# A change to a kernel

A Trainium2 kernel in Tile for eight cores. Each change is traced through the code before it is run; then its result is given, and at the end why.

## The inputs

From the reference program:

~~~python
D_MODEL = 1024
BATCH = 1
SEQ = 512
DEPTH = 1
CONV_CH = 512
CONV_K = 3
N_HEADS = 8
HEAD_DIM = 64
N_KV = 2
HPG = N_HEADS // N_KV
ATTN_W = N_HEADS * HEAD_DIM
KV_W = N_KV * HEAD_DIM
MIX_W = CONV_CH + ATTN_W
CMP_BLOCK = 32
CMP_STRIDE = 16
CMP_HIDDEN = 256
SEL_BLOCK = 64
SEL_TOP = 16
WINDOW = 512
Q_BLOCK = 64
N_GATES = 3 * N_HEADS
PEER_HEADS = 8
PEER_NKEYS = 128
PEER_EXPERTS = PEER_NKEYS * PEER_NKEYS
PEER_DKEY = 256
PEER_TOPK = 16
PEER_CHUNK = 128
EPS = 1e-6
NEG_INF = -1e30
FORCE = 1e4
COL_SIZES = [CONV_CH, CONV_CH, CONV_CH, ATTN_W, KV_W, KV_W, KV_W, KV_W, KV_W, KV_W, N_GATES]
IN_COLS = sum(COL_SIZES)
SPLIT_POINTS = list(np.cumsum(COL_SIZES)[:-1])
kernel_name = "hybrid_conv_nsa_peer_layer"
_drawn_inputs = setup_float32
def setup_float32(seed: int = 0) -> dict:
    key = jax.random.key(0)
    ks = jax.random.split(key, 20)
    f32 = jnp.float32
    nrm = lambda k, shape, sc: jax.random.normal(k, shape, f32) * sc
    L = DEPTH
    return {
        "x": nrm(ks[0], (BATCH, SEQ, D_MODEL), 1.0),
        "ln1": 1.0 + nrm(ks[1], (L, D_MODEL), 0.02),
        "w_in": nrm(ks[2], (L, D_MODEL, IN_COLS), D_MODEL ** -0.5),
        "conv_w": nrm(ks[3], (L, CONV_K, CONV_CH), CONV_K ** -0.5),
        "cmp_pos_k": nrm(ks[4], (L, CMP_BLOCK, HEAD_DIM), 0.1),
        "cmp_pos_v": nrm(ks[5], (L, CMP_BLOCK, HEAD_DIM), 0.1),
        "cmp_k_w1": nrm(ks[6], (L, CMP_BLOCK * HEAD_DIM, CMP_HIDDEN), (CMP_BLOCK * HEAD_DIM) ** -0.5),
        "cmp_k_w2": nrm(ks[7], (L, CMP_HIDDEN, HEAD_DIM), CMP_HIDDEN ** -0.5),
        "cmp_v_w1": nrm(ks[8], (L, CMP_BLOCK * HEAD_DIM, CMP_HIDDEN), (CMP_BLOCK * HEAD_DIM) ** -0.5),
        "cmp_v_w2": nrm(ks[9], (L, CMP_HIDDEN, HEAD_DIM), CMP_HIDDEN ** -0.5),
        "gn_conv": 1.0 + nrm(ks[10], (L, CONV_CH), 0.02),
        "gn_attn": 1.0 + nrm(ks[11], (L, ATTN_W), 0.02),
        "w_out": nrm(ks[12], (L, MIX_W, D_MODEL), MIX_W ** -0.5),
        "ln2": 1.0 + nrm(ks[13], (L, D_MODEL), 0.02),
        "peer_wq": nrm(ks[14], (L, D_MODEL, PEER_HEADS * PEER_DKEY), D_MODEL ** -0.5),
        "peer_subkeys": nrm(ks[15], (L, PEER_HEADS, 2, PEER_NKEYS, PEER_DKEY // 2), (PEER_DKEY // 2) ** -0.5),
        "peer_u": nrm(ks[16], (L, PEER_EXPERTS, D_MODEL), D_MODEL ** -0.5),
        "peer_v": nrm(ks[17], (L, PEER_EXPERTS, D_MODEL), 0.5),
        "ln_f": 1.0 + nrm(ks[18], (D_MODEL,), 0.02),
    }
def setup_float32(seed=0):
    import zlib
    import numpy as np
    out = dict(_drawn_inputs(seed))
    spreads = {}
    factors = {'cmp_pos_k': 2.694, 'ln_f': 2.903}
    for name, (base, spread) in spreads.items():
        noise = np.random.default_rng([zlib.crc32(name.encode()), seed]).standard_normal(out[name].shape)
        drawn = base * np.exp(spread * noise) if base else spread * noise
        out[name] = __import__('jax').numpy.asarray(drawn.astype(out[name].dtype))
    for name, factor in factors.items():
        out[name] = (out[name] * factor).astype(out[name].dtype)
    return out
def setup_inputs():
    return {k: jnp.asarray(v).astype(jnp.bfloat16) for k, v in setup_float32(0).items()}
~~~

## The kernel

This version passes the check below. Parts that the changes do not touch are left out, as marked.

~~~python
import concourse.tile as tile
import concourse.bass as bass
from concourse import mybir
BF = mybir.dt.bfloat16
F32 = mybir.dt.float32
I32 = mybir.dt.int32
U32 = mybir.dt.uint32
AF = mybir.ActivationFunctionType
ALU = mybir.AluOpType
AX = mybir.AxisListType
RG = [list(range(8))]
NEG = -1e30
EPS = 1e-6
GRP = [("kc", 0), ("vc", 64), ("q", 128), ("ch", 192), ("ks", 256), ("cb", 320),
       ("kw", 384), ("cc", 448), ("vs", 512), ("vw", 576)]
def input_shard_spec():
    s8 = ("core_a", "core_b", "hbm")
    return {
        "conv_w": (None, None, s8),
        "peer_wq": (None, None, s8),
        "peer_subkeys": (None, s8, None, None, None),
        "peer_u": (None, s8, None),
        "peer_v": (None, s8, None),
    }
def bc(ap, dim, n):
    a = ap.unsqueeze(dim)
    shp = list(a.shape)
    shp[dim] = n
    return a.to_broadcast(shp)
def kernel(tc, ins, outs):
    nc = tc.nc
    V, S, G, T, SY = nc.vector, nc.scalar, nc.gpsimd, nc.tensor, nc.sync
# ... lines 33 to 43 stand in the diff
    ms_cm = tc.manual_schedule(engines={ET.PE, ET.Activation, ET.DVE, ET.Pool, ET.SP})
    ms_cm.__enter__()
    sb_cm = tc.sbuf_pool(name="sb", bufs=1)
    sb = sb_cm.__enter__()
    ps_cm = tc.psum_pool(name="ps", bufs=1)
    ps = ps_cm.__enter__()
    def pa(shape, dt, name):
        return ps.tile(shape, dt, name=name, tag="pa", bufs=2)
    def pu(shape, dt, name):
        return ps.tile(shape, dt, name=name, tag="pu", bufs=2)
    def pc(shape, dt, name):
        return ps.tile(shape, dt, name=name, tag="pc", bufs=2)
    bigB = sb.tile([128, 8192], BF, name="bigB", tag="B")
    x = bigB[:, 0:4096].rearrange("p (i d) -> p i d", i=4)
    xT = bigB[:, 4096:8192].rearrange("p (k t) -> p k t", k=8)
    ln1r = sb.tile([1, 1024], BF, name="ln1r")
    for i in range(4):
# ... lines 61 to 67 stand in the diff
    src = {"q": 1536 + pid * 64, "ch": pid * 64, "cb": 512 + pid * 64, "cc": 1024 + pid * 64,
           "kc": 2048 + grp * 64, "vc": 2176 + grp * 64, "ks": 2304 + grp * 64,
           "vs": 2432 + grp * 64, "kw": 2560 + grp * 64, "vw": 2688 + grp * 64}
    posn = sb.tile([32, 2, 64], BF, name="posn")
    for n_, (nm, o) in enumerate(GRP):
        SY.dma_start(out=w[:, :, o:o + 64], in_=wi[:, :, bass.ds(src[nm], 64)])
        if n_ == 1:
            for b, pn in enumerate(["cmp_pos_k", "cmp_pos_v"]):
                SY.dma_start(out=posn[:, b, :], in_=ins[pn][0])
    SY.dma_start(out=w[:, :, 640:643], in_=wi[:, :, bass.ds(2816 + pid * 3, 3)])
    w2 = sb.tile([128, 2, 2, 64], BF, name="w2")
    for b, (wn, w2n) in enumerate([("cmp_k_w1", "cmp_k_w2"), ("cmp_v_w1", "cmp_v_w2")]):
        for hf in range(2):
            SY.dma_start(out=w1[b * 64:(b + 1) * 64, hf * 16:hf * 16 + 16],
                         in_=ins[wn][0, hf * 1024:hf * 1024 + 1024].rearrange("(l d) h -> d l h", d=64))
        SY.dma_start(out=w2[:, b], in_=ins[w2n][0].rearrange("(m p) d -> p m d", p=128))
    cw = sb.tile([128, 3], BF, name="cw")
    SY.dma_start(out=cw[64:128, :], in_=ins["conv_w"][0].rearrange("k c -> c k"))
    gnT = sb.tile([128, 8], BF, name="gnT")
    SY.dma_start(out=gnT[0:64, :], in_=ins["gn_attn"][0].rearrange("(r p) -> p r", p=64))
    SY.dma_start(out=gnT[64:128, :], in_=ins["gn_conv"][0].rearrange("(r p) -> p r", p=64))
    ln2T = sb.tile([128, 8], BF, name="ln2T")
    SY.dma_start(out=ln2T[:], in_=ins["ln2"][0].rearrange("(k p) -> p k", p=128))
    xo = sb.tile([64, 1024], BF, name="xo")
    SY.dma_start(out=xo[:], in_=ins["x"][0, bass.ds(pid * 64, 64), :])
    wo = sb.tile([128, 8, 1024], BF, name="wo", tag="C")
# ... lines 94 to 106 stand in the diff
    vcA = sb.tile([31, 65], BF, name="vcA")
    V.memset(vcA[:], 1.0)
    nmb = sb.tile([128, 2, 4, 65], BF, name="nmb")
    V.memset(nmb[:], 0.0)
    blk1 = sb.tile([128, 128], BF, name="blk1")
    V.memset(blk1[:], 0.0)
    V.memset(blk1[0:64, 0:64], 1.0)
    V.memset(blk1[64:128, 64:128], 1.0)
    zer = sb.tile([128, 128], F32, name="zer")
    V.memset(zer[:], 0.0)
    qTs = [sb.tile([65, 512], BF, name=f"qT{b}") for b in range(2)]
# ... lines 118 to 125 stand in the diff
    lnp = [pa([128, 512], F32, f"lnp{hf}") for hf in range(2)]
    for hf in range(2):
# ... lines 128 to 135 stand in the diff
    xn = [sb.tile([128, 1024], BF, name=f"xn{i}", tag="us", bufs=4) for i in range(4)]
    def square(i):
        if i != 2:
            S.activation(xn[i][:], x[:, i, :], AF.Square, accum_out=ss[:, i:i + 1])
        else:
            V.scalar_tensor_tensor(out=xn[i][:], in0=x[:, i, :], scalar=1.0, in1=x[:, i, :], op0=ALU.mult, op1=ALU.mult, accum_out=ss[:, i:i + 1])
    def rstd(i):
# ... lines 143 to 174 stand in the diff
    V.tensor_copy(posT[:], ppos[:])
    cmsk = sb.tile([128, 128], BF, name="cmsk")
    G.affine_select(out=cmsk[:], in_=zer[:], pattern=[[-1, 128]], compare_op=ALU.is_ge, fill=NEG, base=0, channel_multiplier=1)
    cmskT = sb.tile([128, 128], BF, name="cmskT")
    G.affine_select(out=cmskT[:], in_=zer[:], pattern=[[1, 128]], compare_op=ALU.is_ge, fill=NEG, base=0, channel_multiplier=-1)
    bmsk = sb.tile([128, 4, 31], BF, name="bmsk")
    G.affine_select(out=bmsk[:], in_=zer[:, 0:124].rearrange("p (i n) -> p i n", i=4), pattern=[[128, 4], [-16, 31]], compare_op=ALU.is_ge, fill=NEG, base=-31, channel_multiplier=1)
    hasc = sb.tile([128, 4], F32, name="hasc")
    G.affine_select(out=hasc[:], in_=onesf[:, 0:4], pattern=[[128, 4]], compare_op=ALU.is_ge, fill=0.0, base=-31, channel_multiplier=1)
    def proj(base):
        p = pa([128, 512], F32, "pp")
        for k in range(8):
            T.matmul(p[:], lhsT=w[:, k, base:base + 128], rhs=xT[:, k, :], start=k == 0, stop=k == 7)
        return p
    H = slice(64, 128)
    p = proj(0)
    bk = sb.tile([128, 32, 31], BF, name="bk", tag="bk")
    win = p[:].rearrange("p (n l) -> p l n", l=16)
    for jh in range(2):
        V.tensor_tensor(out=bk[:, jh * 16:jh * 16 + 16, :], in0=win[:, :, jh:jh + 31], in1=bc(posT[:, jh * 16:jh * 16 + 16], 2, 31), op=ALU.add)
    ch = sb.tile([128, 512], F32, name="ch", tag="ch")
    cb = sb.tile([128, 512], F32, name="cb", tag="cb")
    z = sb.tile([128, 514], F32, name="z", tag="z")
    yv = sb.tile([128, 512], F32, name="yv", tag="yv")
    cwf = sb.tile([128, 3], F32, name="cwf")
    mixT = sb.tile([128, 512], BF, name="mixT", tag="mixT")
    G.memset(z[H, 0:2], 0.0)
    G.tensor_copy(cwf[H, :], cw[H, :])
    p = proj(128)
    V.tensor_scalar(out=qTs[0][0:64, :], in0=p[0:64, :], scalar1=0.125, scalar2=None, op0=ALU.mult)
    S.copy(ch[H, :], p[H, :])
    G.tensor_copy(qTs[1][0:64, :], qTs[0][0:64, :])
# ... lines 207 to 219 stand in the diff
            T.transpose(pn[:, i * 128:(i + 1) * 128], nmb[:, b, i, :], idb[:])
        V.tensor_copy(qTs[b][64:65, :], pn[64:65, :])
    PT = {}
    def sexp(b):
        PTb = sb.tile([128, 4, 512], BF, name="PT", tag="Gs", bufs=2)
        for j in range(4):
            n = 512 - j * 128
            st = (pa if j % 2 else pu)([128, 512], F32, "st")
            T.matmul(st[:, 0:n], lhsT=kTs[b][:, j * 128:(j + 1) * 128], rhs=qTs[b][:, j * 128:512], start=True, stop=False)
# ... lines 229 to 252 stand in the diff
    def hidden(b):
        ph = pc([128, 2, 31], F32, f"ph{b}")
        R_ = slice(b * 64, b * 64 + 64)
        for m in range(2):
            for l in range(32):
                T.matmul(ph[:, m, :], lhsT=w1[R_, l, m * 128:(m + 1) * 128], rhs=bk[R_, l, :], start=l == 0, stop=l == 31)
        phf = ph[:].rearrange("p m n -> p (m n)")
        S.activation(hy[:, b], phf, AF.Square, scale=0.21145928)
        V.tensor_copy(hx[:, b], phf)
        V.scalar_tensor_tensor(out=hy[:, b], in0=hy[:, b], scalar=1.0, in1=hx[:, b], op0=ALU.add, op1=ALU.mult)
# ... lines 263 to 277 stand in the diff
        T.matmul(psc[:, i, :], lhsT=qTs[0][0:64, i * 128:(i + 1) * 128], rhs=kcT[:], start=False, stop=i == 3)
    nmc = sb.tile([128, 4], F32, name="nmc")
    V.tensor_reduce(out=nmc[:], in_=psc[:], axis=AX.X, op=ALU.max, negate=True)
    ec = sb.tile([128, 4, 31], F32, name="ec")
# ... lines 282 to 305 stand in the diff
    pcT = sb.tile([31, 4, 128], BF, name="pcT")
    V.tensor_copy(pcT[:], ptc[:])
# ... lines 308 to 343 stand in the diff
    mg = sb.tile([128, 8, 64], F32, name="mg", tag="lnb")
    V.tensor_tensor(out=mg[:], in0=mixR[:], in1=bc(gn32[:], 2, 64), op=ALU.mult)
    pss = pc([128, 64], F32, "pss")
    for r in range(8):
        T.matmul(pss[:], lhsT=blk1[:], rhs=sq[:, r, :], start=r == 0, stop=r == 7)
    rmx = sb.tile([128, 64], F32, name="rmx")
    V.tensor_scalar(out=rmx[:], in0=pss[:], scalar1=1.0 / 512, scalar2=EPS, op0=ALU.mult, op1=ALU.add)
    S.activation(rmx[:], rmx[:], AF.Ln)
# ... lines 352 to 357 stand in the diff
        T.matmul(hT[:, d, :], lhsT=xo[:, ds_], rhs=idb[0:64, 0:64], start=True, stop=False)
        for r in range(8):
            T.matmul(hT[:, d, :], lhsT=wo[:, r, ds_], rhs=mn[:, r, :], start=False, stop=r == 7)
    sq2 = sb.tile([128, 8, 64], BF, name="sq2", tag="sq")
    S.activation(sq2[:], hT[:], AF.Square)
    hl = sb.tile([128, 8, 64], F32, name="hl", tag="cb")
    V.tensor_tensor(out=hl[:], in0=hT[:], in1=bc(l2f[:], 2, 64), op=ALU.mult)
    ps2 = pc([128, 64], F32, "ps2")
    for d in range(8):
        T.matmul(ps2[:], lhsT=onesb[:], rhs=sq2[:, d, :], start=d == 0, stop=d == 7)
    r2 = sb.tile([128, 64], F32, name="r2")
    V.tensor_scalar(out=r2[:], in0=ps2[:], scalar1=1.0 / 1024, scalar2=EPS, op0=ALU.mult, op1=ALU.add)
    S.activation(r2[:], r2[:], AF.Ln)
# ... lines 371 to 379 stand in the diff
        for r in range(8):
            T.matmul(hp[hf][:], lhsT=mn[:, r, :], rhs=wo[:, r, hf * 512:(hf + 1) * 512], start=False, stop=r == 7)
    skT = sb.tile([128, 2, 128], BF, name="skT")
    psk = pc([128, 2, 128], BF, "psk")
# ... lines 384 to 401 stand in the diff
    G.iota(ior[:], pattern=[[1, 16]], base=0, channel_multiplier=0, allow_small_or_imprecise_dtypes=True)
    thr = sb.tile([128, 16], F32, name="thr")
    G.iota(thr[:, 0:5], pattern=[[16, 5]], base=0, channel_multiplier=0, allow_small_or_imprecise_dtypes=True)
    G.iota(thr[:, 5:16], pattern=[[2, 11]], base=80, channel_multiplier=0, allow_small_or_imprecise_dtypes=True)
    selm = sb.tile([128, 4, 64], BF, name="selm")
    G.memset(selm[:], 0.0)
    for c in range(4):
        V.tensor_reduce(out=selm[:, c, c * 16:c * 16 + 16], in_=idb[:].rearrange("p (r t) -> p t r", r=8), axis=AX.X, op=ALU.add)
    Hg = sb.tile([128, 16, 512], BF, name="Hg", tag="B")
    hps = {}
    def experts(e, ks=range(8)):
        if 0 in ks:
            hps[e] = pa([128, 512], F32, "ph")
        for k in ks:
            T.matmul(hps[e][:], lhsT=uT[:, e, k, :], rhs=xav[:, k], start=k == 0, stop=k == 7)
        if 7 in ks:
            S.activation(Hg[:, e, :], hps[e][:], AF.Gelu_apprx_tanh)
    qq = sb.tile([128, 2, 512], BF, name="qq", tag="ch")
    for c in range(2):
        pq = pa([128, 512], F32, "pq")
        for k in range(8):
            T.matmul(pq[:], lhsT=wq[:, k, c * 128:(c + 1) * 128], rhs=xav[:, k], start=k == 0, stop=k == 7)
        (S.copy if c == 0 else V.tensor_copy)(qq[:, c, :], pq[:])
    sc = []
    for i2 in range(2):
        psx = pc([128, 2, 2, 128], F32, "psx")
        for i in range(2):
            for c in range(2):
                ii = i2 * 2 + i
                T.matmul(psx[:, i, c, :], lhsT=qq[:, c, ii * 128:(ii + 1) * 128], rhs=skT[:, c, :], start=True, stop=True)
        sct = sb.tile([128, 2, 2, 128], F32, name="sc", tag="sc", bufs=2)
        S.copy(sct[:], psx[:])
# ... lines 434 to 440 stand in the diff
        tmp = [sb.tile([128, 128], F32, name="tmp", tag="tmp", bufs=2) for _ in range(2)]
        val = [sc[i // 2][:, i % 2, c, :] for c in range(2)]
        for c in range(2):
            V.max(out=sv[:, i, c, 0:8], in_=val[c])
        for c in range(2):
            V.match_replace(out=tmp[c][:], in_to_replace=sv[:, i, c, 0:8], in_values=val[c], imm_value=-3e38)
        for c in range(2):
            V.max(out=sv[:, i, c, 8:16], in_=tmp[c][:])
        for c in range(2):
            V.max_index(out=si[:, i, c, 0:8], in_max=sv[:, i, c, 0:8], in_values=val[c])
        for c in range(2):
            V.max_index(out=si[:, i, c, 8:16], in_max=sv[:, i, c, 8:16], in_values=tmp[c][:])
    cand = sb.tile([128, 4, 102], F32, name="cand", tag="bk")
    V.tensor_tensor(out=cand[:, :, 0:80].rearrange("p i (a b) -> p i a b", a=5), in0=bc(sv[:, :, 0, 0:5], 3, 16), in1=bc(sv[:, :, 1, :], 2, 5), op=ALU.add)
    V.tensor_tensor(out=cand[:, :, 80:102].rearrange("p i (a b) -> p i a b", a=11), in0=bc(sv[:, :, 0, 5:16], 3, 2), in1=bc(sv[:, :, 1, 0:2], 2, 11), op=ALU.add)
    best = sb.tile([128, 4, 16], F32, name="best")
    pos = sb.tile([128, 4, 16], U32, name="pos")
    for i0 in range(0, 4, 2):
        tm2 = [sb.tile([128, 102], F32, name="tm2", tag="tm2", bufs=2) for _ in range(2)]
        for d in range(2):
            V.max(out=best[:, i0 + d, 0:8], in_=cand[:, i0 + d, :])
        for d in range(2):
            V.match_replace(out=tm2[d][:], in_to_replace=best[:, i0 + d, 0:8], in_values=cand[:, i0 + d, :], imm_value=-3e38)
        for d in range(2):
            V.max(out=best[:, i0 + d, 8:16], in_=tm2[d][:])
        for d in range(2):
            V.max_index(out=pos[:, i0 + d, 0:8], in_max=best[:, i0 + d, 0:8], in_values=cand[:, i0 + d, :])
        for d in range(2):
            V.max_index(out=pos[:, i0 + d, 8:16], in_max=best[:, i0 + d, 8:16], in_values=tm2[d][:])
# ... lines 470 to 472 left out
    V.tensor_tensor(out=eg[:], in0=best[:], in1=best[:, :, 0:1].to_broadcast([128, 4, 16]), op=ALU.subtract)
    S.activation(eg[:], eg[:], AF.Exp)
    sif = sb.tile([128, 4, 2, 16], F32, name="sif")
    V.tensor_copy(sif[:], si[:])
    ds1 = sb.tile([128, 4, 16], F32, name="ds1")
    V.tensor_copy(ds1[:, :, 0:1], sif[:, :, 0, 0:1])
    V.tensor_tensor(out=ds1[:, :, 1:16], in0=sif[:, :, 0, 1:16], in1=sif[:, :, 0, 0:15], op=ALU.subtract)
    pf = sb.tile([128, 4, 16], F32, name="pf")
    V.tensor_copy(pf[:], pos[:])
    m14 = sb.tile([128, 4, 16], U32, name="m14")
    mf = sb.tile([128, 4, 16], F32, name="mf")
    V.tensor_scalar(out=mf[:], in0=pf[:], scalar1=80.0, scalar2=14.0, op0=ALU.is_lt, op1=ALU.mult)
    V.tensor_scalar(out=m14[:], in0=mf[:], scalar1=1.0, scalar2=None, op0=ALU.add)
    V.tensor_tensor(out=m14[:], in0=pos[:], in1=m14[:], op=ALU.bitwise_and)
    r2f = sb.tile([128, 4, 16], F32, name="r2f")
    V.tensor_copy(r2f[:], m14[:])
    def lookup(v, pp, cmpv, op, tab):
        oh = sb.tile([128, 4, 16, 16], F32, name="oh", tag="xl")
        ohv = oh[:].rearrange("p i k r -> p (i k) r")
        V.tensor_tensor(out=ohv, in0=bc(pp[:].rearrange("p i k -> p (i k)"), 2, 16), in1=bc(cmpv[:], 1, 64), op=op)
        V.tensor_tensor(out=oh[:], in0=oh[:], in1=bc(tab, 2, 16), op=ALU.mult)
        V.tensor_reduce(out=rt[:, :, v, :], in_=oh[:], axis=AX.X, op=ALU.add)
    rs3 = sb.tile([16, 3, 512], BF, name="rs3", tag="z")
    def send(v):
        prt = pc([16, 512], BF, "prt")
        for i in range(4):
            T.transpose(prt[:, i * 128:(i + 1) * 128], rt[:, i, v, :], idb[:])
        V.tensor_copy(rs3[:, v, :], prt[:])
    lookup(0, pf, thr, ALU.is_ge, ds1[:])
    V.tensor_reduce(out=zg[:], in_=eg[:], axis=AX.X, op=ALU.add)
    V.reciprocal(zg[:], zg[:])
# ... lines 504 to 525 stand in the diff
        Ah = sb.tile([128, 128, 16], BF, name="Ah", tag="us", bufs=4)
        ts_ = slice(c * 16, c * 16 + 16)
        V.tensor_tensor(out=Bh[:], in0=iotT[:], in1=bc(rr[:, 1, ts_], 1, 128), op=ALU.is_equal)
        V.tensor_tensor(out=Ah[:], in0=iotT[:], in1=bc(rr[:, 0, ts_], 1, 128), op=ALU.is_equal)
        V.tensor_tensor(out=Ah[:], in0=Ah[:], in1=bc(rr[:, 2, ts_], 1, 128), op=ALU.mult)
        oneh[c] = (Bh, Ah)
    Gss = {}
    def gates(c, part):
        Bh, Ah = oneh[c]
        if part == 0:
            Gss[c] = sb.tile([128, 8, 16, 16], BF, name="Gs", tag="Gs", bufs=2)
        Gs = Gss[c]
        for t4 in (part * 2, part * 2 + 1):
            pg = pc([128, 4, 128], F32, "pg")
            for t in range(4):
                T.matmul(pg[:, t, :], lhsT=Bh[:, :, t4 * 4 + t], rhs=Ah[:, :, t4 * 4 + t], start=True, stop=True)
            S.copy(Gs[:, :, :, t4 * 4:t4 * 4 + 4].rearrange("p s i t -> p t (s i)"), pg[:])
        if part == 1:
            collective(Gr[:, c], Gs[:].rearrange("p s i t -> p s (i t)"), rearrange="R p S f -> S p R f")
    Acs = {}
    def gated(c):
        ts_ = slice(c * 16, c * 16 + 16)
        Acs[c] = sb.tile([128, 16, 8, 16], BF, name="Ac", tag="Ac", bufs=2)
        V.tensor_tensor(out=Acs[c][:], in0=Gr[:, c].rearrange("p r (i t) -> p i r t", i=16),
                        in1=Hg[:].rearrange("p i (r t) -> p i r t", r=8)[:, :, :, ts_], op=ALU.mult)
    Ys = {}
    def values(c, hf, es=range(16)):
        if 0 in es:
            if hf == 0:
                Ys[c] = sb.tile([128, 1024], BF, name="Y", tag="sc", bufs=2)
            Ys[c, hf] = pu([128, 512], F32, "pyt")
        pyt = Ys[c, hf]
        for e in es:
            T.matmul(pyt[:], lhsT=Acs[c][:, e].rearrange("p r t -> p (r t)"), rhs=vt[:, e, hf * 512:(hf + 1) * 512], start=e == 0, stop=e == 15)
        if 15 in es:
            (V.tensor_copy if hf == 0 else S.copy)(Ys[c][:, hf * 512:(hf + 1) * 512], pyt[:])
    def add(c, hf):
        T.matmul(hp[hf][:], lhsT=selm[:, c, :], rhs=Yr[:, c, hf * 512:(hf + 1) * 512], start=False, stop=c == 3, skip_group_check=True)
    SEND = "R (S t) f -> S (R t) f"
    onehots(0)
    experts(9)
    experts(10)
# ... lines 568 to 578 stand in the diff
    Yr = sb.tile([128, 4, 1024], BF, name="Yr", tag="xa")
    yr = sb.tile([64, 8, 1024], BF, name="yr", tag="U")
    gated(0)
    onehots(2)
    gated(1)
# ... lines 584 to 599 stand in the diff
    add(1, 0)
# ... lines 601 to 606 stand in the diff
    ss3 = sb.tile([64, 2], F32, name="ss3")
    hlf = sb.tile([64, 1024], F32, name="hlf", tag="xl")
    jk3 = sb.tile([64, 1024], BF, name="jk3", tag="yv")
    yo = sb.tile([64, 1024], BF, name="yo")
    def norm():
        for hf in range(2):
            S.activation(jk3[:, hf * 512:(hf + 1) * 512], hp[hf][:], AF.Square, accum_out=ss3[:, hf:hf + 1])
        for hf in range(2):
            V.tensor_tensor(out=hlf[:, hf * 512:(hf + 1) * 512], in0=hp[hf][:], in1=lnfb[:, hf * 512:(hf + 1) * 512], op=ALU.mult)
        V.tensor_tensor(out=ss3[:, 0:1], in0=ss3[:, 0:1], in1=ss3[:, 1:2], op=ALU.add)
        V.tensor_scalar(out=ss3[:, 0:1], in0=ss3[:, 0:1], scalar1=1.0 / 1024, scalar2=EPS, op0=ALU.mult, op1=ALU.add)
        S.activation(ss3[:, 0:1], ss3[:, 0:1], AF.Ln)
        S.activation(ss3[:, 0:1], ss3[:, 0:1], AF.Exp, scale=-0.5)
        V.tensor_scalar(out=yo[:, 0:512], in0=hlf[:, 0:512], scalar1=ss3[:, 0:1], scalar2=None, op0=ALU.mult)
        S.activation(yo[:, 512:1024], hlf[:, 512:1024], AF.Copy, scale=ss3[:, 0:1])
# ... lines 622 to 637 stand in the diff
    SY.dma_start(out=outv[48:64], in_=yr[48:64])
    ps_cm.__exit__(None, None, None)
    sb_cm.__exit__(None, None, None)
    ms_cm.__exit__(None, None, None)
    lp.__exit__(None, None, None)
~~~

## The check

Each version is built for the chip and then run in the instruction-level simulator with its race detector on. The run must end, and the outputs must be finite and agree with the reference within bounds. A version can fail by a data race, a semaphore race, a deadlock, NaN or inf, wrong values, a read of memory that it has not written, or a refusal by the build. The simulator fills memory that was never written with NaN and refuses most reads of bytes that still belong to an earlier tile. Tile gives a tile its slot at its first write; tiles of one tag take their slots in the order in which the code first writes them, while other ready work may be reordered; a deadlock over slots is found when the kernel is built.

## Change 1, to the kernel above

~~~diff
--- before.py
+++ after.py
@@ -33,11 +33,19 @@
     pid = nc.partition_id()
     grp = pid // 4
     S.preload_act_table_set("natural_log_exp_and_others")
+    block = []
+    def enter(*outs, n=1):
+        cm = tc.collective(replica_groups=RG, shared_outs=list(outs), sems=n)
+        block[:] = [cm, cm.__enter__()]
+        return block[1]
+    def leave():
+        block[0].__exit__(None, None, None)
     def collective(out, in_, **pat):
-        with tc.collective(replica_groups=RG, shared_outs=[out], sems=1) as cc:
-            (sem,) = cc.sems
-            inc = cc.remote_dma_broadcast_einops(out, in_, remote_sem=sem, **pat)
-            cc.wait_inc(sem, inc, acquire=[out])
+        cc = block[1]
+        (sem,) = cc.sems
+        inc = cc.remote_dma_broadcast_einops(out, in_, remote_sem=sem, **pat)
+        cc.wait_inc(sem, inc, acquire=[out])
+        leave()
     lp = nc.allow_low_precision(reason="sums of small integers, exact in bf16")
     lp.__enter__()
     ET = mybir.EngineType
@@ -61,7 +69,7 @@
         SY.dma_start(out=x[:, i, :], in_=ins["x"][0, i * 128:(i + 1) * 128, :])
         if i == 0:
             SY.dma_start(out=ln1r[:], in_=ins["ln1"][:, :])
-    bigA = sb.tile([128, 8 * 644 + 32 * 256], BF, name="bigA", tag="A")
+    bigA = sb.tile([128, 16384], BF, name="bigA")
     w = bigA[:, 0:8 * 644].rearrange("p (k c) -> p k c", k=8)
     w1 = bigA[:, 8 * 644:8 * 644 + 32 * 256].rearrange("p (l h) -> p l h", l=32)
     wi = ins["w_in"][0].rearrange("(k p) c -> p k c", p=128)
@@ -94,13 +102,15 @@
     for r in range(0, 8, 4):
         SY.dma_start(out=wo[64:128, r:r + 4, :], in_=ins["w_out"][0, r * 64:r * 64 + 256, :].rearrange("(r p) c -> p r c", p=64))
         SY.dma_start(out=wo[0:64, r:r + 4, :], in_=ins["w_out"][0, 512 + r * 64:512 + r * 64 + 256, :].rearrange("(r p) c -> p r c", p=64))
-    wrm = sb.tile([128, 512], BF, name="wrm", tag="mixT")
+    wrm = sb.tile([128, 512], BF, name="wrm")
     V.memset(wrm[:], 0.0)
     onesb = sb.tile([128, 128], BF, name="onesb")
     V.memset(onesb[:], 1.0)
     idb = sb.tile([128, 128], BF, name="idb")
     onesf = sb.tile([128, 128], F32, name="onesf")
     V.memset(onesf[:], 1.0)
+    idf = sb.tile([128, 128], F32, name="idf")
+    G.affine_select(out=idf[:], in_=onesf[:], pattern=[[-1, 128]], compare_op=ALU.is_equal, fill=0.0, base=0, channel_multiplier=1)
     G.affine_select(out=idb[:], in_=onesf[:], pattern=[[-1, 128]], compare_op=ALU.is_equal, fill=0.0, base=0, channel_multiplier=1)
     vvA = sb.tile([128, 4, 2, 65], BF, name="vvA")
     V.memset(vvA[:], 1.0)
@@ -118,8 +128,10 @@
     kTs = [sb.tile([65, 512], BF, name=f"kT{b}") for b in range(2)]
     for b in range(2):
         V.memset(kTs[b][64:65, :], 1.0)
-    pw = pc([128, 512], F32, "pw")
+    mixR = sb.tile([128, 8, 64], BF, name="mixR")
+    enter(mixR[:])
     def spin(n):
+        pw = pc([128, 512], F32, "pw")
         for _ in range(n):
             T.matmul(pw[:], lhsT=wrm[:, 0:128], rhs=wrm[:], start=True, stop=True)
     spin(4)
@@ -128,8 +140,8 @@
         T.matmul(lnp[hf][:], lhsT=onesb[0:1, :], rhs=ln1r[:, hf * 512:(hf + 1) * 512], start=True, stop=True)
     lnb = sb.tile([128, 1024], BF, name="lnb", tag="lnb")
     for hf in range(2):
-        S.copy(lnb[:, hf * 512:(hf + 1) * 512], lnp[hf][:])
-    spin(8)
+        V.tensor_copy(lnb[:, hf * 512:(hf + 1) * 512], lnp[hf][:])
+    spin(9)
     ss = sb.tile([128, 4], F32, name="ss")
     rs = sb.tile([128, 4], F32, name="rs")
     xl = sb.tile([128, 1024], F32, name="xl", tag="xl")
@@ -143,32 +155,42 @@
         V.tensor_scalar(out=rs[:, i:i + 1], in0=ss[:, i:i + 1], scalar1=1.0 / 1024, scalar2=EPS, op0=ALU.mult, op1=ALU.add)
         S.activation(rs[:, i:i + 1], rs[:, i:i + 1], AF.Ln)
         S.activation(rs[:, i:i + 1], rs[:, i:i + 1], AF.Exp, scale=-0.5)
+    def scaled(i):
+        V.scalar_tensor_tensor(out=xn[i][:], in0=x[:, i, :], scalar=rs[:, i:i + 1], in1=lnb[:], op0=ALU.mult, op1=ALU.mult)
     def turn_x(i):
         pt = pu([128, 8, 128], BF, "ptx")
         for k in range(8):
             T.transpose(pt[:, k, :], xn[i][:, k * 128:(k + 1) * 128], idb[:])
-        V.tensor_copy(xT[:, 0:5, i * 128:(i + 1) * 128], pt[:, 0:5, :])
-        S.copy(xT[:, 5:8, i * 128:(i + 1) * 128], pt[:, 5:8, :])
+        return pt
+    def keep_x(i, pt, split):
+        t_ = slice(i * 128, (i + 1) * 128)
+        if split:
+            V.tensor_copy(xT[:, 0:split, t_], pt[:, 0:split, :])
+        S.copy(xT[:, split:8, t_], pt[:, split:8, :])
     G.tensor_tensor(out=xl[:], in0=x[:, 1, :], in1=lnb[:], op=ALU.mult)
     square(0)
     square(1)
     rstd(0)
     square(2)
-    V.scalar_tensor_tensor(out=xn[0][:], in0=x[:, 0, :], scalar=rs[:, 0:1], in1=lnb[:], op0=ALU.mult, op1=ALU.mult)
     square(3)
+    scaled(0)
     rstd(1)
     rstd(2)
+    S.activation(xn[1][:], xl[:], AF.Copy, scale=rs[:, 1:2])
     rstd(3)
-    S.activation(xn[1][:], xl[:], AF.Copy, scale=rs[:, 1:2])
-    turn_x(0)
-    spin(2)
-    V.scalar_tensor_tensor(out=xn[2][:], in0=x[:, 2, :], scalar=rs[:, 2:3], in1=lnb[:], op0=ALU.mult, op1=ALU.mult)
-    turn_x(1)
-    V.scalar_tensor_tensor(out=xn[3][:], in0=x[:, 3, :], scalar=rs[:, 3:4], in1=lnb[:], op0=ALU.mult, op1=ALU.mult)
-    spin(2)
-    turn_x(2)
-    spin(2)
-    turn_x(3)
+    scaled(2)
+    p0 = turn_x(0)
+    spin(1)
+    keep_x(0, p0, 0)
+    p1 = turn_x(1)
+    spin(1)
+    scaled(3)
+    keep_x(1, p1, 4)
+    p2 = turn_x(2)
+    spin(1)
+    keep_x(2, p2, 5)
+    p3 = turn_x(3)
+    keep_x(3, p3, 5)
     posT = sb.tile([128, 32], F32, name="posT")
     ppos = pc([128, 32], BF, "ppos")
     T.transpose(ppos[:], posn[:].rearrange("l b d -> l (b d)"), idb[0:32, 0:32])
@@ -207,13 +229,12 @@
     p = proj(256)
     V.tensor_copy(kTs[0][0:64, :], p[0:64, :])
     S.copy(cb[H, :], p[H, :])
-    def smax(b):
-        for i in range(4):
-            n = (i + 1) * 128
-            s_ = ps.tile([128, 512], F32, name="s_", tag=f"h{i % 2}", bufs=1)
-            T.matmul(s_[:, 0:n], lhsT=qTs[0][0:64, i * 128:n], rhs=kTs[b][0:64, 0:n], start=True, stop=False)
-            T.matmul(s_[:, i * 128:n], lhsT=idb[:], rhs=cmsk[:], start=False, stop=True)
-            V.tensor_reduce(out=nmb[:, b, i, 64:65], in_=s_[:, 0:n], axis=AX.X, op=ALU.max, negate=True)
+    def smax(b, i):
+        n = (i + 1) * 128
+        s_ = ps.tile([128, 512], F32, name="s_", tag=f"h{i % 2}", bufs=1)
+        T.matmul(s_[:, 0:n], lhsT=qTs[0][0:64, i * 128:n], rhs=kTs[b][0:64, 0:n], start=True, stop=False)
+        T.matmul(s_[:, i * 128:n], lhsT=idb[:], rhs=cmsk[:], start=False, stop=True)
+        V.tensor_reduce(out=nmb[:, b, i, 64:65], in_=s_[:, 0:n], axis=AX.X, op=ALU.max, negate=True)
     def smaxT(b):
         pn = pc([65, 512], BF, "pn")
         for i in range(4):
@@ -229,24 +250,6 @@
             T.matmul(st[:, 0:128], lhsT=idb[:], rhs=cmskT[:], start=False, stop=True)
             PT[b, j] = PTb[:, j]
             S.activation(PT[b, j][:, 0:n], st[:, 0:n], AF.Exp)
-    p = proj(384)
-    smax(0)
-    V.tensor_copy(kTs[1][0:64, :], p[0:64, :])
-    V.tensor_tensor(out=z[H, 2:514], in0=p[H, :], in1=ch[H, :], op=ALU.mult)
-    gts = sb.tile([128, 4, 3], F32, name="gts")
-    for i2 in range(2):
-        pv = pa([128, 2, 131], F32, "pv")
-        for i in range(2):
-            for k in range(8):
-                T.matmul(pv[:, i, :], lhsT=xT[:, k, (i2 * 2 + i) * 128:(i2 * 2 + i + 1) * 128], rhs=w[:, k, 512:643], start=k == 0, stop=k == 7)
-        S.copy(vvA[:, i2 * 2:i2 * 2 + 2, :, 0:64], pv[:, :, 0:128].rearrange("p i (b d) -> p i b d", b=2))
-        S.activation(gts[:, i2 * 2:i2 * 2 + 2, :], pv[:, :, 128:131], AF.Exp, scale=-1.0)
-    S.activation(yv[H, :], z[H, 2:514], AF.Copy, scale=cwf[H, 2:3])
-    smaxT(0)
-    smax(1)
-    sexp(0)
-    S.activation(gts[:], gts[:], AF.Ln, bias=onesf[:, 0:1])
-    S.activation(gts[:], gts[:], AF.Exp, scale=-1.0)
     hx = sb.tile([128, 2, 62], F32, name="hx")
     hy = sb.tile([128, 2, 62], F32, name="hy")
     hid = sb.tile([128, 2, 2, 31], BF, name="hid")
@@ -263,15 +266,39 @@
         S.activation(hy[:, b], hy[:, b], AF.Exp, scale=-1.5957691216057308)
         S.activation(hy[:, b], hy[:, b], AF.Ln, bias=onesf[:, 0:1])
         S.activation(hy[:, b], hy[:, b], AF.Exp, scale=-1.0)
+    def hidden_out(b):
         V.tensor_tensor(out=hid[:, b].rearrange("p m n -> p (m n)"), in0=hx[:, b], in1=hy[:, b], op=ALU.mult)
-    smaxT(1)
+    gts = sb.tile([128, 4, 3], F32, name="gts")
+    def vproj(i2):
+        pv = pa([128, 2, 131], F32, "pv")
+        for i in range(2):
+            for k in range(8):
+                T.matmul(pv[:, i, :], lhsT=xT[:, k, (i2 * 2 + i) * 128:(i2 * 2 + i + 1) * 128], rhs=w[:, k, 512:643], start=k == 0, stop=k == 7)
+        S.copy(vvA[:, i2 * 2:i2 * 2 + 2, :, 0:64], pv[:, :, 0:128].rearrange("p i (b d) -> p i b d", b=2))
+        S.activation(gts[:, i2 * 2:i2 * 2 + 2, :], pv[:, :, 128:131], AF.Exp, scale=-1.0)
+    smax(0, 0)
+    smax(0, 1)
+    p = proj(384)
+    V.tensor_copy(kTs[1][0:64, :], p[0:64, :])
+    smax(0, 2)
+    smax(0, 3)
+    V.tensor_tensor(out=z[H, 2:514], in0=p[H, :], in1=ch[H, :], op=ALU.mult)
     hidden(0)
-    sexp(1)
+    smax(1, 0)
+    smax(1, 1)
+    smaxT(0)
+    hidden_out(0)
+    smax(1, 2)
+    smax(1, 3)
+    hidden(1)
+    sexp(0)
     pk = pc([64, 31], F32, "pk")
     for m in range(2):
         T.matmul(pk[:], lhsT=w2[:, 0, m, :], rhs=hid[:, 0, m, :], start=m == 0, stop=m == 1)
     kcT = sb.tile([64, 31], BF, name="kcT")
     V.tensor_copy(kcT[:], pk[:])
+    smaxT(1)
+    hidden_out(1)
     psc = pc([128, 4, 31], F32, "psc")
     T.matmul(psc[:].rearrange("p i n -> p (i n)"), lhsT=idb[:], rhs=bmsk[:].rearrange("p i n -> p (i n)"), start=True, stop=False)
     for i in range(4):
@@ -282,24 +309,12 @@
     V.tensor_tensor(out=ec[:], in0=psc[:], in1=bc(nmc[:], 2, 31), op=ALU.add)
     pcb = sb.tile([128, 4, 31], BF, name="pcb")
     S.activation(pcb[:], ec[:], AF.Exp)
-    hidden(1)
-    V.tensor_tensor(out=gts[:, :, 0], in0=gts[:, :, 0], in1=hasc[:], op=ALU.mult)
-    rz = sb.tile([128, 4, 3], F32, name="rz")
-    ot = [sb.tile([128, 2, 2, 64], F32, name=f"ot{g}") for g in range(2)]
-    osw = sb.tile([128, 4, 64], F32, name="osw")
-    ob = sb.tile([128, 4, 64], BF, name="ob")
-    for g in range(2):
-        po = ps.tile([128, 2, 2, 65], F32, name="po", tag=f"h{g}", bufs=1)
-        for ii in range(2):
-            i = g * 2 + ii
-            for b in range(2):
-                for j in range(i + 1):
-                    T.matmul(po[:, ii, b, :], lhsT=PT[b, j][:, (i - j) * 128:(i - j + 1) * 128], rhs=vvA[:, j, b, :], start=j == 0, stop=j == i)
-        gs = slice(g * 2, g * 2 + 2)
-        V.reciprocal(rz[:, gs, 1:3], po[:, :, :, 64])
-        V.tensor_tensor(out=rz[:, gs, 1:3], in0=rz[:, gs, 1:3], in1=gts[:, gs, 1:3], op=ALU.mult)
-        V.tensor_tensor(out=ot[g][:], in0=po[:, :, :, 0:64], in1=bc(rz[:, gs, 1:3], 3, 64), op=ALU.mult)
-        G.tensor_tensor(out=osw[:, gs, :], in0=ot[g][:, :, 0, :], in1=ot[g][:, :, 1, :], op=ALU.add)
+    vproj(0)
+    sexp(1)
+    vproj(1)
+    S.activation(gts[:], gts[:], AF.Ln, bias=onesf[:, 0:1])
+    S.activation(gts[:], gts[:], AF.Exp, scale=-1.0)
+    S.activation(yv[H, :], z[H, 2:514], AF.Copy, scale=cwf[H, 2:3])
     ptc = pc([31, 4, 128], BF, "ptc")
     for i in range(4):
         T.transpose(ptc[:, i, :], pcb[:, i, :], idb[:])
@@ -308,36 +323,78 @@
     pvc = pc([31, 64], F32, "pvc")
     for m in range(2):
         T.matmul(pvc[:], lhsT=hid[:, 1, m, :], rhs=w2[:, 1, m, :], start=m == 0, stop=m == 1)
-    S.copy(vcA[:, 0:64], pvc[:])
-    poc = pa([128, 4, 65], F32, "poc")
-    for i in range(4):
-        T.matmul(poc[:, i, :], lhsT=pcT[:, i, :], rhs=vcA[:], start=True, stop=True)
-    V.reciprocal(rz[:, :, 0], poc[:, :, 64])
-    V.tensor_tensor(out=rz[:, :, 0], in0=rz[:, :, 0], in1=gts[:, :, 0], op=ALU.mult)
+    V.tensor_copy(vcA[:, 0:64], pvc[:])
+    V.tensor_tensor(out=gts[:, :, 0], in0=gts[:, :, 0], in1=hasc[:], op=ALU.mult)
+    V.scalar_tensor_tensor(out=yv[H, :], in0=z[H, 1:513], scalar=cwf[H, 1:2], in1=yv[H, :], op0=ALU.mult, op1=ALU.add)
+    V.scalar_tensor_tensor(out=yv[H, :], in0=z[H, 0:512], scalar=cwf[H, 0:1], in1=yv[H, :], op0=ALU.mult, op1=ALU.add)
+    G.tensor_tensor(out=mixT[H, :], in0=yv[H, :], in1=cb[H, :], op=ALU.mult)
+    rz = sb.tile([128, 4, 3], F32, name="rz")
+    ot = [sb.tile([128, 2, 2, 64], F32, name=f"ot{g}") for g in range(2)]
+    osw = sb.tile([128, 4, 64], F32, name="osw")
+    ob = sb.tile([128, 4, 64], BF, name="ob")
+    pos_ = []
+    for g in range(2):
+        po = ps.tile([128, 2, 2, 65], F32, name="po", tag=f"h{g}", bufs=1)
+        for ii in range(2):
+            i = g * 2 + ii
+            for b in range(2):
+                for j in range(i + 1):
+                    T.matmul(po[:, ii, b, :], lhsT=PT[b, j][:, (i - j) * 128:(i - j + 1) * 128], rhs=vvA[:, j, b, :], start=j == 0, stop=j == i)
+        if g == 0:
+            poc = pa([128, 4, 65], F32, "poc")
+            for i in range(4):
+                T.matmul(poc[:, i, :], lhsT=pcT[:, i, :], rhs=vcA[:], start=True, stop=True)
+            V.reciprocal(rz[:, :, 0], poc[:, :, 64])
+            V.tensor_tensor(out=rz[:, :, 0], in0=rz[:, :, 0], in1=gts[:, :, 0], op=ALU.mult)
+        gs = slice(g * 2, g * 2 + 2)
+        V.reciprocal(rz[:, gs, 1:3], po[:, :, :, 64])
+        V.tensor_tensor(out=rz[:, gs, 1:3], in0=rz[:, gs, 1:3], in1=gts[:, gs, 1:3], op=ALU.mult)
+        V.tensor_tensor(out=ot[g][:], in0=po[:, :, :, 0:64], in1=bc(rz[:, gs, 1:3], 3, 64), op=ALU.mult)
+        V.tensor_tensor(out=osw[:, gs, :], in0=ot[g][:, :, 0, :], in1=ot[g][:, :, 1, :], op=ALU.add)
     pto = pc([64, 4, 128], BF, "pto")
     for i in range(4):
         V.scalar_tensor_tensor(out=ob[:, i, :], in0=poc[:, i, 0:64], scalar=rz[:, i, 0:1], in1=osw[:, i, :], op0=ALU.mult, op1=ALU.add)
         T.transpose(pto[:, i, :], ob[:, i, :], idb[:])
-    V.scalar_tensor_tensor(out=yv[H, :], in0=z[H, 1:513], scalar=cwf[H, 1:2], in1=yv[H, :], op0=ALU.mult, op1=ALU.add)
-    V.scalar_tensor_tensor(out=yv[H, :], in0=z[H, 0:512], scalar=cwf[H, 0:1], in1=yv[H, :], op0=ALU.mult, op1=ALU.add)
-    G.tensor_tensor(out=mixT[H, :], in0=yv[H, :], in1=cb[H, :], op=ALU.mult)
-    S.copy(mixT[0:64, :], pto[:].rearrange("p i t -> p (i t)"))
+        if i % 2:
+            S.copy(mixT[0:64, (i - 1) * 128:(i + 1) * 128], pto[:, i - 1:i + 1, :].rearrange("p i t -> p (i t)"))
     gn32 = sb.tile([128, 8], F32, name="gn32")
     l2f = sb.tile([128, 8], F32, name="l2f")
     G.tensor_copy(gn32[:], gnT[:])
     G.tensor_copy(l2f[:], ln2T[:])
-    mixR = sb.tile([128, 8, 64], BF, name="mixR")
+    ua = bigA[:].rearrange("p (e d) -> p e d", e=16)
+    vt = ua
+    def load_u(e, src="peer_u"):
+        SY.dma_start(out=ua[:, e:e + 2, :], in_=ins[src][0, e * 128:(e + 2) * 128, :].rearrange("(i p) d -> p i d", p=128))
+    def turn_u(e):
+        pt = pu([128, 8, 128], BF, "ptu")
+        for k in range(8):
+            T.transpose(pt[:, k, :], ua[:, e, k * 128:(k + 1) * 128], idb[:])
+        return pt
+    def keep_u(e, pt, split):
+        if split:
+            S.copy(uT[:, e, 0:split], pt[:, 0:split])
+        if split < 8:
+            V.tensor_copy(uT[:, e, split:8], pt[:, split:8])
+    for e in range(0, 8, 2):
+        load_u(e)
+    uT = sb.tile([128, 16, 8, 128], BF, name="uT", tag="U")
+    us_ = []
+    for e in range(4):
+        us_.append(turn_u(e))
+        if e >= 1:
+            keep_u(e - 1, us_[e - 1], 3)
     collective(mixR[:], mixT[:].rearrange("p (s t) -> p s t", s=8), rearrange="R p S t -> S p R t")
-    ua = sb.tile([128, 16, 1024], BF, name="ua", tag="A")
+    keep_u(3, us_[3], 3)
+    xa = sb.tile([128, 8, 512], BF, name="xa", tag="xa")
+    enter(xa[:])
     wq = sb.tile([128, 8, 256], BF, name="wq")
     sk = sb.tile([128, 2, 128], BF, name="sk")
     lnfb = sb.tile([64, 1024], BF, name="lnfb")
     G.tensor_copy(wq[0:1, 0, 0:1], mixR[0:1, 0, 0:1])
     SY.dma_start(out=wq[:], in_=ins["peer_wq"][0].rearrange("(k p) c -> p k c", p=128))
     SY.dma_start(out=sk[:], in_=ins["peer_subkeys"][0, 0].rearrange("c n d -> n c d"))
-    def load_u(e):
-        SY.dma_start(out=ua[:, e:e + 2, :], in_=ins["peer_u"][0, e * 128:(e + 2) * 128, :].rearrange("(i p) d -> p i d", p=128))
-    for e in range(0, 8, 2):
+    SY.dma_start(out=lnfb[:], in_=bc(ins["ln_f"][:], 0, 64))
+    for e in range(8, 16, 2):
         load_u(e)
     sq = sb.tile([128, 8, 64], BF, name="sq", tag="sq")
     S.activation(sq[:], mixR[:], AF.Square)
@@ -352,6 +409,7 @@
     S.activation(rmx[:], rmx[:], AF.Exp, scale=-0.5)
     mn = sb.tile([128, 8, 64], BF, name="mn")
     V.tensor_tensor(out=mn[:], in0=mg[:], in1=bc(rmx[:], 1, 8), op=ALU.mult)
+    spin(2)
     hT = pa([128, 8, 64], F32, "hT")
     for d in range(8):
         ds_ = slice(d * 128, (d + 1) * 128)
@@ -371,9 +429,8 @@
     S.activation(r2[:], r2[:], AF.Exp, scale=-0.5)
     xnT = sb.tile([128, 8, 64], BF, name="xnT")
     V.tensor_tensor(out=xnT[:], in0=hl[:], in1=bc(r2[:], 1, 8), op=ALU.mult)
-    xa = sb.tile([128, 8, 512], BF, name="xa", tag="xa")
-    collective(xa[:], xnT[:].rearrange("p k t -> p (k t)"), repeat="R p f -> S p R f")
-    xav = xa[:].rearrange("p r (k t) -> p k r t", k=8)
+    hTs = sb.tile([128, 8, 64], F32, name="hTs", tag="yv")
+    S.copy(hTs[:], hT[:])
     hp = [ps.tile([64, 512], F32, name=f"hp{hf}", tag=f"h{hf}", bufs=1) for hf in range(2)]
     for hf in range(2):
         T.matmul(hp[hf][:], lhsT=idb[0:64, 0:64], rhs=xo[:, hf * 512:(hf + 1) * 512], start=True, stop=False)
@@ -384,18 +441,15 @@
     for c in range(2):
         T.transpose(psk[:, c, :], sk[:, c, :], idb[:])
     V.tensor_copy(skT[:], psk[:])
-    uT = sb.tile([128, 16, 8, 128], BF, name="uT", tag="U")
-    def turn_u(e, copy):
-        pt = pu([128, 8, 128], BF, "ptu")
-        for k in range(8):
-            T.transpose(pt[:, k, :], ua[:, e, k * 128:(k + 1) * 128], idb[:])
-        copy(uT[:, e], pt[:])
-    for e in range(8):
-        turn_u(e, V.tensor_copy if e % 2 == 0 else S.copy)
-    G.tensor_copy(ua[0:1, 8:16, 0:1], xa[0:1, 0, 0:8])
-    for e in range(8, 16, 2):
-        load_u(e)
-    SY.dma_start(out=lnfb[:], in_=bc(ins["ln_f"][:], 0, 64))
+    for e in range(4, 8):
+        keep_u(e, turn_u(e), 3)
+    collective(xa[:], xnT[:].rearrange("p k t -> p (k t)"), repeat="R p f -> S p R f")
+    xav = xa[:].rearrange("p r (k t) -> p k r t", k=8)
+    rr = sb.tile([128, 3, 64], BF, name="rr")
+    enter(rr[:])
+    G.tensor_copy(ua[0:1, 0:8, 0:1], xa[0:1, 0, 0:8])
+    for e in range(0, 8, 2):
+        load_u(e, "peer_v")
     iotT = sb.tile([128, 128, 16], BF, name="iotT")
     G.iota(iotT[:], pattern=[[1, 128], [0, 16]], base=0, channel_multiplier=0, allow_small_or_imprecise_dtypes=True)
     ior = sb.tile([128, 16], F32, name="ior")
@@ -434,7 +488,9 @@
         sc.append(sct)
     for e in range(7):
         experts(e)
-        turn_u(8 + e, S.copy)
+        keep_u(8 + e, turn_u(8 + e), 8)
+        if e % 2:
+            load_u(7 + e, "peer_v")
     sv = sb.tile([128, 4, 2, 16], F32, name="sv")
     si = sb.tile([128, 4, 2, 16], U32, name="si")
     for i in range(4):
@@ -504,22 +560,21 @@
     V.tensor_tensor(out=rt[:, :, 2, :], in0=eg[:], in1=bc(zg[:], 2, 16), op=ALU.mult)
     lookup(1, r2f, ior, ALU.is_equal, sif[:, :, 1, :])
     experts(7)
-    turn_u(15, S.copy)
+    keep_u(15, turn_u(15), 8)
+    load_u(14, "peer_v")
     send(0)
     send(2)
     experts(8)
     send(1)
-    rr = sb.tile([128, 3, 64], BF, name="rr")
-    with tc.collective(replica_groups=RG, shared_outs=[rr[:]], sems=1) as cc:
-        (sem,) = cc.sems
-        inc = 0
-        for v in range(3):
-            inc += cc.remote_dma_broadcast_einops(rr[:, v, :], rs3[:, v, :], remote_sem=sem, rearrange="R k (S t) -> S (R k) t")
-        cc.wait_inc(sem, inc, acquire=[rr[:]])
-    vt = sb.tile([128, 16, 1024], BF, name="vt", tag="A")
-    for e in range(0, 16, 2):
-        SY.dma_start(out=vt[:, e:e + 2, :], in_=ins["peer_v"][0, e * 128:(e + 2) * 128, :].rearrange("(i p) d -> p i d", p=128))
+    cc = block[1]
+    (sem,) = cc.sems
+    inc = 0
+    for v in range(3):
+        inc += cc.remote_dma_broadcast_einops(rr[:, v, :], rs3[:, v, :], remote_sem=sem, rearrange="R k (S t) -> S (R k) t")
+    cc.wait_inc(sem, inc, acquire=[rr[:]])
+    leave()
     Gr = sb.tile([128, 4, 8, 256], BF, name="Gr", tag="C")
+    enter(Gr[:, 0])
     oneh = {}
     def onehots(c):
         Bh = sb.tile([128, 128, 16], BF, name="Bh", tag="us", bufs=4)
@@ -568,11 +623,13 @@
     experts(11)
     gates(0, 0)
     gates(0, 1)
+    enter(Gr[:, 1])
     onehots(1)
     experts(12)
     experts(13)
     gates(1, 0)
     gates(1, 1)
+    enter(Gr[:, 2])
     experts(14)
     experts(15)
     S.preload_act_table_set("natural_log_exp_and_others")
@@ -584,16 +641,20 @@
     values(0, 0)
     gates(2, 0)
     gates(2, 1)
+    enter(Yr[:, 0])
     values(0, 1)
     onehots(3)
     gated(2)
     collective(Yr[:, 0], Ys[0][:], rearrange=SEND)
+    enter(Gr[:, 3])
     gates(3, 0)
     gates(3, 1)
+    enter(Yr[:, 1])
     values(1, 0)
     values(1, 1)
     gated(3)
     collective(Yr[:, 1], Ys[1][:], rearrange=SEND)
+    enter(Yr[:, 2])
     add(0, 0)
     add(0, 1)
     values(2, 0)
@@ -601,6 +662,7 @@
     add(1, 1)
     values(2, 1)
     collective(Yr[:, 2], Ys[2][:], rearrange=SEND)
+    cc = enter(yr[0:48], Yr[:, 3, 0:512], n=2)
     values(3, 0, range(8))
     add(2, 0)
     add(2, 1)
@@ -622,16 +684,18 @@
     norm()
     values(3, 0, range(8, 16))
     outv = outs[0][0].rearrange("(r q) d -> q r d", q=64)
-    with tc.collective(replica_groups=RG, shared_outs=[yr[0:48], Yr[:, 3, 0:512]], sems=2) as cc:
-        s0, s1 = cc.sems
-        i0 = cc.remote_dma_broadcast_einops(yr[0:48], yo[0:48, :], remote_sem=s0, repeat="R p f -> S p R f")
-        i1 = cc.remote_dma_broadcast_einops(Yr[:, 3, 0:512], Ys[3][:, 0:512], remote_sem=s1, rearrange=SEND)
-        cc.wait_inc(s1, i1, acquire=[Yr[:, 3, 0:512]])
-        cc.wait_inc(s0, i0, acquire=[yr[0:48]])
+    s0, s1 = cc.sems
+    i0 = cc.remote_dma_broadcast_einops(yr[0:48], yo[0:48, :], remote_sem=s0, repeat="R p f -> S p R f")
+    i1 = cc.remote_dma_broadcast_einops(Yr[:, 3, 0:512], Ys[3][:, 0:512], remote_sem=s1, rearrange=SEND)
+    cc.wait_inc(s1, i1, acquire=[Yr[:, 3, 0:512]])
+    cc.wait_inc(s0, i0, acquire=[yr[0:48]])
+    leave()
+    enter(Yr[:, 3, 512:1024])
     SY.dma_start(out=outv[0:48], in_=yr[0:48])
     values(3, 1)
     add(3, 0)
     collective(Yr[:, 3, 512:1024], Ys[3][:, 512:1024], rearrange=SEND)
+    enter(yr[48:64])
     add(3, 1)
     norm()
     collective(yr[48:64], yo[48:64, :], repeat="R p f -> S p R f")
~~~

### Trace

1. Inventory of the diff, in order.
- `enter`/`leave` split the collective's `with` block. `collective` now uses `block[1]`, then leaves.
- `bigA` becomes [128,16384] BF (32768 B) with its own tag. Tag "A" goes.
- `wrm` leaves tag "mixT". `idf` is new.
- `mixR` is allocated and entered early. `spin` takes a `pc` tile per call.
- The `lnb` copies move to V. `scaled`, `turn_x`, `keep_x` are reordered.
- `smax(b, i)`, `hidden`/`hidden_out` and `vproj` are split and reordered. Attention output moves, and `osw` goes from G to V.
- `mixT` is copied in pairs. `ua = vt` views `bigA`. `load_u`, `turn_u`, `keep_u` run earlier.
- `xa`, `rr`, `Gr`, `Yr`, `yr` are entered early. `hTs` takes tag "yv". `peer_v` streams into `ua`.

2. Enter/leave pairing. The sequence is mixR; xa; rr; Gr0 (left in `gates(0,1)`); Gr1; Gr2; Yr0; Gr3; Yr1; Yr2; (yr[0:48], Yr[:,3,0:512]) with n=2; Yr[:,3,512:1024]; yr[48:64]. Each is left before the next enter, so `block[1]` is always the intended one. The `cc = enter(..., n=2)` at Yr2's end meets no `collective` call before `s0, s1 = cc.sems`. Paired throughout.

3. Can a peer write an entered output while it is in use here?
- `mixR` and `rr` have no earlier users.
- `xa` has no earlier holder of its tag. Its first local read is the `G.tensor_copy` after the wait.
- `Gr` shares tag "C" with `wo`, whose last reads are the `hp` matmuls, before `enter(Gr[:, 0])`.
- `Yr` shares "xa" with `xa`, last read by `experts(15)`. That stands before `Yr = sb.tile` and `enter(Yr[:, 0])`.
- `yr` shares "U" with `uT`, also last read by `experts(15)`.
- `yr[48:64]` is entered while `outv[0:48]` is stored, on disjoint partitions. `Yr[:, 3, 512:1024]` is entered before `add(3, 0)` reads columns 0:512, also disjoint.

No entered range has a local access between its enter and its wait.

4. Does the early enter create a cross-core cycle? All cores run the same order. Each enter depends only on earlier work, and each send on peers reaching the same enter, which precedes that send in every program. Semaphores for a block are taken at its enter, as in the old `with`. How ready signals and semaphore reuse are built is not printed.

5. `bigA` aliasing. `w` is elements 0:5152 and `w1` 5152:13344; `ua[:, e]` is e*1024 onward. `load_u(0..6)` writes elements 0:8192 and stands after the last `w` read (`vproj(1)`) and the last `w1` read (`hidden(1)`). `load_u(8..14)` writes 8192:16384, later still. All are accesses of one tile, so the WAR dependencies are tracked.

6. `peer_v` over `peer_u`. Slots 0..7 are turned in `range(4)` and `range(4, 8)`, before the loads into 0..7. In the loop, e=1 loads 8,9 after turning 8 and 9; e=3 loads 10,11; e=5 loads 12,13 after turn 13; e=6 turns 14. After `turn_u(15)`, `load_u(14)` fills 14,15. All 16 rows of `vt` hold `peer_v` before `values(0, 0)`. The marker copy into `ua[0:1, 0:8, 0:1]` is overwritten by the loads.

7. `uT` coverage. `keep_u` with split 3 writes 0:3 on S and 3:8 on V; split 8 writes all on S. Experts 0..3 are kept before or just after the mixR collective, 4..7 next, 8..15 in the loop and after. `experts(7)` and `experts(8)` follow their `keep_u`.

8. PSUM slots: pa 2 + pu 2 + pc 2 + h0 + h1 = 8 banks.
- In the early `turn_u` loop turn 2 needs the slot of turn 0, freed by `keep_u(0)` written before it. Turn 3 needs `keep_u(1)`. `keep_u(3)` comes after the collective, with no `pu` allocation between.
- `poc` (pa) stays live through the `ob` loop; no other pa tile arises there.
- The pc chain ph0, pn, ph1, pk, pn, psc, ptc, pvc, pto has every slot's readers earlier in the text.
- `pw` is never read, so only PE holds it.

Every release precedes the claim, so no slot cycle forms.

9. Same-bank traffic. `S.copy(mixT[0:64, ...], pto[:, i-1:i+1, :])` at i=1 lies between PE transposes into the same bank, and `keep_u` reads one bank from S and V. Within one tensor Tile serializes same-bank pairs of engines. The Trainium skill says a 2-byte transpose overwrites and clears only bits, so columns 0:256 keep their data.

10. Reordered attention.
- `kTs[0]` is written before `smax(0, 0)`; `kTs[1]` after `proj(384)` and before `smax(1, 0)`.
- `smaxT(0)` follows all four `smax(0, i)` and precedes `sexp(0)`; likewise for b=1.
- `hidden_out(0)` precedes `pk`, and `hidden_out(1)` precedes `pvc`.
- `vproj(0)`, `vproj(1)` fill `vvA` and `gts`, then Ln and Exp run, then the `hasc` multiply, then the `rz` uses.
- `yv` is set by S before the two V adds, and G writes `mixT[H]` after them.
- `p[H]` of `proj(384)` is read after `smax(0, 2..3)`, which use only h0/h1.

Every read has its writer above it.

11. Norm reorder. `rstd(i)` precedes `scaled(0)`, `scaled(2)`, `scaled(3)` and the S copy into `xn[1]`. `square` uses `xn[i]` as scratch before the scaled value. `keep_x(0, p0, 0)` skips the empty V slice.

12. Is SBUF still large enough? The eight big tags B 16384, bigA 32768, C 16384, us 16384, xa 8192, U 32768, Gs 8192 and Ac 8192 make 139264 B. The tiles through `mixT` add 34876 (wrm 1024 and idf 512 included), those through `xnT` 17070, the rest about 17608, with `rt`/`zg` estimated since their lines are left out. The total is about 208818 B against about 212992, leaving about 4 KiB; rounding small tiles up to 32 B takes some hundred bytes. The net growth is 1536 B, since tag "A" already held 32768 for `ua`. It fits, though not with much room.

13. Legality. `idf` and `hTs` are written and never read; `hTs` is 2048 B, the size of tag "yv", and is written between `yv` and `jk3`. G touches no PSUM in the new lines. V takes at most one PSUM input in each (`osw` has none).

14. Weighing. No certain fault was found. The riskiest access is `peer_u`/`peer_v` loading into `bigA` over `w`, `w1` and then itself. It is closed by `vproj(1)`, `hidden(1)` and each `turn_u` standing before the overwriting `load_u` on one tracked tile. The remaining doubt is the builder's treatment of ordinary work inside an open collective, and the space margin. The forecast is a pass.

Verdict before the run: it passes the check (chance of passing: 78 in 100).

### Result

The version passed the check.

## Why change 1 passed

A near version deadlocked:

~~~text
concourse.bass_interp.DeadlockException: Deadlock detected!
Tile mixT_315 (needed by I-650, InstTensorTensor from kernel.py::330) is waiting for a slot of tag 'mixT' (without tag= or offset=, a tile's tag is its name) of pool 'sb' (bufs=1); all of that tag's slots are held by wrm_153.
If the tiles on a line above must be live at the same time, raise bufs= for their tag or give some of them another tag.
Core 0, ins I-700, InstMatmult from kernel.py::357 deadlocked waiting for instruction I-698, InstTensorCopy from kernel.py::359 to complete in instruction I-700
[cut]
~~~

From that version to this one:

~~~diff
--- before.py
+++ after.py
@@ -103,5 +103,5 @@
         SY.dma_start(out=wo[64:128, r:r + 4, :], in_=ins["w_out"][0, r * 64:r * 64 + 256, :].rearrange("(r p) c -> p r c", p=64))
         SY.dma_start(out=wo[0:64, r:r + 4, :], in_=ins["w_out"][0, 512 + r * 64:512 + r * 64 + 256, :].rearrange("(r p) c -> p r c", p=64))
-    wrm = sb.tile([128, 512], BF, name="wrm", tag="mixT")
+    wrm = sb.tile([128, 512], BF, name="wrm")
     V.memset(wrm[:], 0.0)
     onesb = sb.tile([128, 128], BF, name="onesb")
@@ -131,6 +131,6 @@
     mixR = sb.tile([128, 8, 64], BF, name="mixR")
     enter(mixR[:])
-    pw = pc([128, 512], F32, "pw")
     def spin(n):
+        pw = pc([128, 512], F32, "pw")
         for _ in range(n):
             T.matmul(pw[:], lhsT=wrm[:, 0:128], rhs=wrm[:], start=True, stop=True)
@@ -433,6 +433,8 @@
     S.copy(hTs[:], hT[:])
     hp = [ps.tile([64, 512], F32, name=f"hp{hf}", tag=f"h{hf}", bufs=1) for hf in range(2)]
-    for d in range(8):
-        T.transpose(hp[d // 4][:, (d % 4) * 128:(d % 4 + 1) * 128], hTs[:, d, :], idf[:])
+    for hf in range(2):
+        T.matmul(hp[hf][:], lhsT=idb[0:64, 0:64], rhs=xo[:, hf * 512:(hf + 1) * 512], start=True, stop=False)
+        for r in range(8):
+            T.matmul(hp[hf][:], lhsT=mn[:, r, :], rhs=wo[:, r, hf * 512:(hf + 1) * 512], start=False, stop=r == 7)
     skT = sb.tile([128, 2, 128], BF, name="skT")
     psk = pc([128, 2, 128], BF, "psk")
~~~

The place that could most easily have broken is the warm-up tile. The change adds `spin(2)` after `mn`, and its matmuls read `wrm` long after `mixT` is first written. In the kernel before the change every `spin` stood before `mixT`, so sharing tag "mixT" was harmless there.

The near version kept `tag="mixT"` with bufs=1. Its message says that `mixT_315` waits for a slot held by `wrm_153`. I-650, at kernel.py::330, is by line count `G.tensor_tensor(out=mixT[H, :], ...)`. By the same count I-698 is the `S.copy` into `mixT[0:64, ...]` and I-700 is a transpose into `pto`, which waits for that copy. PE is therefore stuck ahead of `spin(2)`, the last reader of `wrm`, and `wrm` is never released. In addition, `spin(2)` stands on PE behind the `pss` matmuls, which read `sq`, made from `mixR`, which is filled from `mixT`; its own matmuls read only `wrm`, so it is held by PE's order and not by its data.

The message shows a tag with bufs=1 whose one slot is still held; a tile's release depends on all its accesses, so the slot frees only when its holder's last access is done. The other two hunks of the repair, `pw` and `hp`, touch PSUM tiles that no printed line of the message names. Here `wrm = sb.tile([128, 512], BF, name="wrm")` has its own tag, so `mixT` needs nothing from `wrm`. The cost is 1024 B per partition.

On a chip. No chip run of this version is shown, and a pass in the simulator leaves that open.

The trace in hindsight. The forecast was right, but its reasons missed the decisive risk. Step 1 noted that `wrm` leaves tag "mixT", yet no step listed the added `spin(2)` after `mn`, a read of `wrm` later than the first write of `mixT`. Step 8 walked PSUM slots and no SBUF tag with bufs=1, and step 14 named the `bigA` loads as riskiest instead.

The `bigA` bounds (5152, 13344, 8192) and the growth of 1536 B recount correctly.

Step 12 rested on estimates for left-out tiles, and step 4 on unprinted builder behaviour. The pass settles, for the build and the simulator, that the space fits and that ordinary work inside an open collective is accepted.

To carry over. When a change adds a later use of a scratch tile, check every tile that shares its bufs=1 tag: if the next holder's first write comes before that use, and the use must wait for that holder, by its data or because it stands in its engine's queue behind work that waits for it, the slots deadlock.
